# A change to a kernel

A Trainium2 kernel in Tile. Each change is traced through the code before it is run; then its result is given, and at the end why.

## The inputs

From the reference program:

~~~python
D_MODEL = 2048
BATCH = 1
SEQ = 512
DEPTH = 2
N_MIXERS = 4
HEAD_DIM = 128
N_HEADS = D_MODEL // HEAD_DIM
N_KV_HEADS = 4
GROUP = N_HEADS // N_KV_HEADS
INNER = N_HEADS * HEAD_DIM
KV_WIDTH = N_KV_HEADS * HEAD_DIM
IDX_HEADS = 16
IDX_DIM = 64
DSA_TOPK = 256
MOBA_BLOCK = 256
MOBA_TOPK = 3
RET_HEADS = 8
RET_QK_DIM = D_MODEL // RET_HEADS
RET_V_DIM = 2 * RET_QK_DIM
RET_INNER = RET_HEADS * RET_V_DIM
RET_CHUNK = 128
Q_BLOCK = 128
ROPE_THETA = 10000.0
EPS = 1e-6
NEG = -1e30
A_WIDTHS = (INNER, KV_WIDTH, KV_WIDTH, INNER, IDX_HEADS * IDX_DIM, IDX_DIM, IDX_HEADS)
B_WIDTHS = (INNER, KV_WIDTH, KV_WIDTH, INNER)
C_WIDTHS = (RET_HEADS * RET_QK_DIM, RET_HEADS * RET_QK_DIM, RET_INNER, RET_INNER)
D_WIDTHS = (INNER, INNER, INNER, INNER, N_HEADS)
kernel_name = "hybrid_dsa_moba_retnet_fox_trunk"
_drawn_inputs = setup_inputs
def setup_inputs(seed: int = 0) -> dict:
    key = jax.random.key(seed)
    ks = jax.random.split(key, 21)
    nA, nB, nC, nD = (n_layers_of(m) for m in range(N_MIXERS))
    def dense(k, shape, fan_in):
        return jax.random.normal(k, shape, jnp.float32) * fan_in ** -0.5
    def gain(k, shape):
        return 1.0 + 0.02 * jax.random.normal(k, shape, jnp.float32)
    return {
        'x': jax.random.normal(ks[0], (BATCH, SEQ, D_MODEL), jnp.float32),
        'a_norm': gain(ks[1], (nA, D_MODEL)),
        'a_w_in': dense(ks[2], (nA, D_MODEL, sum(A_WIDTHS)), D_MODEL),
        'a_q_norm': gain(ks[3], (nA, HEAD_DIM)),
        'a_k_norm': gain(ks[4], (nA, HEAD_DIM)),
        'a_w_out': dense(ks[5], (nA, INNER, D_MODEL), INNER),
        'b_norm': gain(ks[6], (nB, D_MODEL)),
        'b_w_in': dense(ks[7], (nB, D_MODEL, sum(B_WIDTHS)), D_MODEL),
        'b_q_norm': gain(ks[8], (nB, HEAD_DIM)),
        'b_k_norm': gain(ks[9], (nB, HEAD_DIM)),
        'b_w_out': dense(ks[10], (nB, INNER, D_MODEL), INNER),
        'c_norm': gain(ks[11], (nC, D_MODEL)),
        'c_w_in': dense(ks[12], (nC, D_MODEL, sum(C_WIDTHS)), D_MODEL),
        'c_gn': gain(ks[13], (nC, RET_INNER)),
        'c_w_out': dense(ks[14], (nC, RET_INNER, D_MODEL), RET_INNER),
        'd_norm': gain(ks[15], (nD, D_MODEL)),
        'd_w_in': dense(ks[16], (nD, D_MODEL, sum(D_WIDTHS)), D_MODEL),
        'd_f_bias': jax.random.uniform(ks[17], (nD, N_HEADS), jnp.float32, minval=1.0, maxval=4.0),
        'd_q_norm': gain(ks[18], (nD, HEAD_DIM)),
        'd_k_norm': gain(ks[19], (nD, HEAD_DIM)),
        'd_w_out': dense(ks[20], (nD, INNER, D_MODEL), INNER),
    }
def setup_inputs(seed=0):
    import zlib
    import numpy as np
    out = dict(_drawn_inputs(seed))
    spreads = {}
    factors = {'a_norm': 4.894,
     'a_q_norm': 8.0,
     'a_k_norm': 8.0,
     'b_norm': 8.0,
     'b_q_norm': 8.0,
     'b_k_norm': 8.0}
    for name, (base, spread) in spreads.items():
        noise = np.random.default_rng([zlib.crc32(name.encode()), seed]).standard_normal(out[name].shape)
        drawn = base * np.exp(spread * noise) if base else spread * noise
        out[name] = __import__('jax').numpy.asarray(drawn.astype(out[name].dtype))
    for name, factor in factors.items():
        out[name] = (out[name] * factor).astype(out[name].dtype)
    return out
~~~

## The kernel

This version passes the check below.

~~~python
from contextlib import ExitStack
import numpy as np
import concourse.bass as bass
import concourse.tile as tile
from concourse import mybir
from concourse.masks import make_identity
F32 = mybir.dt.float32
F32R = mybir.dt.float32r
BF = mybir.dt.bfloat16
AF = mybir.ActivationFunctionType
OP = mybir.AluOpType
PSUM = bass.MemoryType.PSUM
DRAM = bass.MemoryType.DRAM
P = 128
T = 512
D = 2048
KT = D // P
NQ = T // P
HEADS = 16
GROUP = 4
IDXH = 16
KEEP = 128
EPS = 1e-6
NEG = -1e30
GONE = -3e38
QOFF = {3: 0, 2: 512, 0: 896, 1: 1024}
KOFF = {0: 0, 1: 512, 3: 896, 2: 1024}
class Tile:
    def __init__(self, name, src, X, done, cols=P, t0=0, single=False):
        self.name, self.src, self.X, self.done, self.cols, self.t0 = name, src, X, done, cols, t0
        self.single = single
        self.raw = [None] * 4
        self.cut = [None] * 4
        self.z = None
class Paced:
    def __init__(self, engine, per_column):
        self.engine, self.per_column, self.until = engine, per_column, 0.0
    def __getattr__(self, name):
        f = getattr(self.engine, name)
        def issue(out, *args, **kw):
            n = int(np.prod(out.shape[1:])) if name != "max" else int(np.prod(args[0].shape[1:]))
            self.until += 0.07 + self.per_column * n
            return f(out, *args, **kw)
        return issue
    def slot(self, t):
        self.until = max(self.until, t)
class Layer:
    def __init__(self, L, w, wo, X, qg, kg):
        self.L, self.w, self.wo, self.X, self.qg, self.kg = L, w, wo, X, qg, kg
        self.q, self.sc, self.g, self.B, self.V, self.K = {}, {}, {}, {}, {}, {}
        self.qslot = {}
        self.head = 0
        self.slot = -10
        self.open = True
def build(tc, a):
    nc = tc.nc
    ctx = ExitStack()
    pool = lambda name, bufs=1, **k: ctx.enter_context(tc.tile_pool(name=name, bufs=bufs, **k))
    cp = pool("const")
    ap = pool("acts")
    bp = pool("branch")
    wp = pool("weights")
    kp = pool("work")
    dp = pool("dram", space=DRAM)
    pp = pool("psum", space=PSUM)
    ctx.enter_context(tc.manual_schedule())
    def t512(tag, name, dt=F32, bufs=None, p=None, cols=T):
        return (p or kp).tile([P, cols], dt, tag=tag, name=name, **({"bufs": bufs} if bufs else {}))
    def tmp(name):
        return t512("t", name, bufs=5)
    def small(tag, name, bufs=2):
        return kp.tile([P, NQ], F32, tag=tag, name=name, bufs=bufs)
    def ps(tag, name, bufs):
        return pp.tile([P, T], F32, tag=tag, name=name, bufs=bufs)
    pss = lambda name: ps("s", name, 3)
    psm = lambda name: ps("sm", name, 1)
    units = []
    hooks = {}
    fill = []
    now = [0]
    SPLIT = 2
    def later(k, f):
        hooks.setdefault(now[0] + k, []).append(f)
    def at(slot, f):
        hooks.setdefault(slot, []).append(f)
    SLOT, SPARE = 2.6, 0.5
    dve, gps = Paced(nc.vector, 1.05e-3), Paced(nc.gpsimd, 2.1e-3)
    loads = []
    def plan_loads():
        seen = {}
        for i, (t, q) in enumerate(units):
            key = (t.name, q if t.single else q // 2)
            if key not in seen:
                seen[key] = len(loads)
                loads.append([t, q, 1 if t.single else 2, i])
            loads[seen[key]][3] = i
    RAW = 3
    issued = [0]
    def load(upto, most=99):
        while most and issued[0] < len(loads) and (issued[0] < RAW or loads[issued[0] - RAW][3] <= upto):
            t, q, m, _ = loads[issued[0]]
            raw = wp.tile([P, 4 * m, t.cols], F32, tag="raw", name=f"raw_{t.name}_{q}", bufs=RAW)
            src = t.src.rearrange("p (k n) -> p k n", n=t.cols)
            nc.sync.dma_start(raw, src[:, 4 * q:4 * (q + m)])
            for k in range(m):
                t.raw[q + k] = raw[:, 4 * k:4 * k + 4]
            issued[0] += 1
            most -= 1
    def split(i):
        if i >= len(units):
            return
        t, q = units[i]
        hi = wp.tile([P, 4, t.cols], F32R, tag="whi", name=f"whi_{t.name}_{q}", bufs=3)
        lo = wp.tile([P, 4, t.cols], F32R, tag="wlo", name=f"wlo_{t.name}_{q}", bufs=3)
        r = t.raw[q]
        nc.scalar.copy(hi, r)
        eng = gps if fill else dve
        eng.tensor_tensor(lo, r, hi.bitcast(F32), op=OP.subtract)
        t.cut[q] = (hi, lo)
    def products(i):
        t, q = units[i]
        if q == 0:
            t.z = ps("pj", f"z_{t.name}", 3)
        hi, lo = t.cut[q]
        o = t.z[:t.cols, :T - t.t0]
        for k in range(4):
            kt = 4 * q + k
            xh, xl = (x[:, t.t0:] for x in t.X[kt])
            nc.tensor.matmul(o, lhsT=hi[:, k], rhs=xh, start=kt == 0, stop=False)
            nc.tensor.matmul(o, lhsT=hi[:, k], rhs=xl, start=False, stop=False)
            nc.tensor.matmul(o, lhsT=lo[:, k], rhs=xh, start=False, stop=kt == KT - 1)
        if q == 3:
            t.done(t.z)
    def add(t, quarters=range(4)):
        units.extend((t, q) for q in quarters)
    gains = cp.tile([P, 2 * KT + 4], F32, name="gains")
    ident = cp.tile([P, P], F32, name="ident")
    make_identity(nc, ident)
    ones = cp.tile([P, 1], F32, name="ones")
    dve.memset(ones, 1.0)
    ones_bf = cp.tile([P, 1], BF, name="ones_bf")
    dve.memset(ones_bf, 1.0)
    mhalf = cp.tile([P, NQ], F32, name="mhalf")
    dve.memset(mhalf, -0.5)
    cos = cp.tile([P, T], F32, name="cos")
    sin = cp.tile([P, T], F32, name="sin")
    mask = cp.tile([P, 1280], BF, name="mask")
    def colsum(sq, name):
        t = psm(name)
        for j in range(NQ):
            nc.tensor.matmul(t[:, j:j + 1], lhsT=sq[:, j * P:(j + 1) * P], rhs=ones, start=True, stop=True)
        return t[:, :NQ]
    def bcast(col, name):
        t = psm(name)
        for j in range(NQ):
            nc.tensor.transpose(t[:, j * P:(j + 1) * P], col[:, j:j + 1].to_broadcast([P, P]), ident)
        return t
    def cut_hi(hi, src):
        nc.scalar.copy(hi, src)
    def cut_lo(lo, src, hi):
        dve.tensor_tensor(lo, src, hi.bitcast(F32), op=OP.subtract)
    def layer_stats(Y, ssum):
        L = Y.L
        s = colsum(ssum, f"ss{L}")
        def columns():
            ms = small("ms", f"ms{L}", 1)
            dve.tensor_scalar(ms, s, 1.0 / D, EPS, op0=OP.mult, op1=OP.add)
            Y.rc = small("rc", f"rc{L}", 1)
            gps.tensor_tensor(Y.rc, ms, mhalf, op=OP.pow)
            Y.ce = small("ce", f"ce{L}", 1)
            dve.tensor_scalar(Y.ce, ms, EPS, None, op0=OP.mult)
            Y.cq = small("cq", f"cq{L}", 1)
            dve.tensor_scalar(Y.cq, ms, EPS * P, None, op0=OP.mult)
        def rows():
            b = bcast(Y.rc, f"rb{L}")
            def keep():
                Y.rstd = cp.tile([P, T], F32, tag="rstd", name=f"rstd{L}")
                nc.scalar.copy(Y.rstd, b)
            later(1, keep)
        later(1, columns)
        later(2, rows)
    def rope(z, g, name):
        t1 = tmp(f"t1_{name}")
        t2 = tmp(f"t2_{name}")
        dve.scalar_tensor_tensor(t1, z, g, cos, op0=OP.mult, op1=OP.mult)
        for o, i in ((0, 64), (64, 0)):
            dve.scalar_tensor_tensor(t2[o:o + 64], z[i:i + 64], g[i:i + 64], sin[i:i + 64],
                                           op0=OP.mult, op1=OP.mult)
        (dve if fill else gps).tensor_tensor(t1, t1, t2, op=OP.add)
        return t1
    def square(z, name):
        sq = t512("sq", f"sq_{name}", bufs=1)
        nc.scalar.activation(sq, z, AF.Square)
        return sq
    class Norm:
        def __init__(self, z, name):
            self.name = name
            self.sq = square(z, name)
            self.b = [t512(f"b{i}", f"b{i}_{name}", BF, bufs=1) for i in range(3)]
            nc.scalar.copy(self.b[0], self.sq)
        def middle(self):
            eng = dve if fill else gps
            eng.tensor_tensor(self.sq, self.sq, self.b[0], op=OP.subtract)
            nc.scalar.copy(self.b[1], self.sq)
            eng.tensor_tensor(self.b[2], self.sq, self.b[1], op=OP.subtract)
        def sums(self):
            t = psm(f"cs_{self.name}")
            for j in range(NQ):
                for i in range(3):
                    nc.tensor.matmul(t[:, j:j + 1], lhsT=self.b[i][:, j * P:(j + 1) * P], rhs=ones_bf,
                                     start=i == 0, stop=i == 2)
            return t[:, :NQ]
    def k_tile(Y, g):
        n = f"k{Y.L}_{g}"
        early = Y.L == 0 and g == 1
        v = Layer.__new__(Layer)
        def s1():
            v.n = Norm(v.z, n)
            v.r = rope(v.z, Y.kg, n)
        def s2():
            v.n.middle()
        def s2b():
            v.s = v.n.sums()
        def s3():
            u = small("u", f"u_{n}")
            dve.scalar_tensor_tensor(u, v.s, 1.0 / P, Y.ce, op0=OP.mult, op1=OP.add)
            v.rk = small("rk", f"rk_{n}", 1)
            gps.tensor_tensor(v.rk, u, mhalf, op=OP.pow)
        def s4():
            v.b = bcast(v.rk, f"b_{n}")
        def s5():
            dve.tensor_tensor(v.r, v.r, v.b, op=OP.mult)
            p, th, tl = (bp, "bh15", "bl15") if early else (kp, "kh", "kl")
            kh = t512(th, f"kh_{n}", F32R, p=p)
            kl = t512(tl, f"kl_{n}", F32R, p=p)
            cut_hi(kh, v.r)
            Y.K[g] = (kh, kl)
        def s6():
            cut_lo(Y.K[g][1], v.r, Y.K[g][0])
        def done(z):
            v.z = z
            for k, f in ((1, s1), (2, s2), (3, s2b), (4, s3), (5, s4), (6, s5), (7, s6)):
                later(k, f)
        add(Tile(n, Y.w[16 + g], Y.X, done))
    def v_tile(Y, g):
        n = f"v{Y.L}_{g}"
        early = Y.L == 0 and g == 1
        v = Layer.__new__(Layer)
        def s1():
            v.t = tmp(f"vt_{n}")
            dve.tensor_tensor(v.t, v.z, Y.rstd, op=OP.mult)
        def s2():
            v.p = psm(f"tv_{n}")
            for j in range(NQ):
                nc.tensor.transpose(v.p[:, j * P:(j + 1) * P], v.t[:, j * P:(j + 1) * P], ident)
        def s3():
            p, th, tl = (bp, "bh14", "bl14") if early else (kp, "vh", "vl")
            vh = t512(th, f"vh_{n}", F32R, p=p)
            vl = t512(tl, f"vl_{n}", F32R, p=p)
            cut_hi(vh, v.p)
            cut_lo(vl, v.p, vh)
            Y.V[g] = (vh, vl)
        def done(z):
            v.z = z
            for k, f in ((1, s1), (2, s2), (3, s3)):
                later(k, f)
        add(Tile(n, Y.w[20 + g], Y.X, done))
    def q_tile(Y, h):
        n = f"q{Y.L}_{h}"
        early = Y.L == 0 and h < 4
        v = Layer.__new__(Layer)
        def s1():
            v.n = Norm(v.z, n)
            v.r = rope(v.z, Y.qg, n)
        def s2b():
            v.s = v.n.sums()
        def s2():
            v.n.middle()
            p, th, tl = (bp, f"bh{9 - h}", f"bl{9 - h}") if early else (kp, "qh", "ql")
            qh = t512(th, f"qh_{n}", F32R, p=p)
            ql = t512(tl, f"ql_{n}", F32R, p=p)
            cut_hi(qh, v.r)
            cut_lo(ql, v.r, qh)
            Y.q[h] = (qh, ql)
        def s3():
            u = small("u", f"u_{n}")
            dve.tensor_tensor(u, v.s, Y.cq, op=OP.add)
            sc = small("sc", f"sc_{n}", 6)
            gps.tensor_tensor(sc, u, mhalf, op=OP.pow)
            Y.sc[h] = sc
        def done(z):
            v.z = z
            Y.qslot[h] = now[0]
            for k, f in ((1, s1), (2, s2), (3 + early, s2b), (4 + early, s3)):
                later(k, f)
        add(Tile(n, Y.w[h], Y.X, done))
    def g_tile(Y, h):
        n = f"g{Y.L}_{h}"
        early = Y.L == 0 and h < 4
        v = Layer.__new__(Layer)
        def s1():
            v.gz = tmp(f"gz_{n}")
            dve.tensor_tensor(v.gz, v.z, Y.rstd, op=OP.mult)
            v.th = tmp(f"th_{n}")
            nc.scalar.activation(v.th, v.gz, AF.Tanh, scale=0.5)
        def s2():
            if early:
                u = t512(f"b{'hl'[h % 2]}{11 - h // 2}", f"gu_{n}", p=bp)
            else:
                u = t512("gu", f"gu_{n}", bufs=2)
            dve.scalar_tensor_tensor(u, v.th, 1.0, v.gz, op0=OP.add, op1=OP.mult)
            Y.g[h] = u
        def done(z):
            v.z = z
            later(1, s1)
            later(2, s2)
        add(Tile(n, Y.w[24 + h], Y.X, done))
    QT = (3, 2, 0, 1)
    def attend(Y, h):
        n = f"{Y.L}_{h}"
        qh, ql = Y.q.pop(h)
        kh, kl = Y.K[h // GROUP]
        v = Layer.__new__(Layer)
        banks = [pss(f"s{i}_{n}") for i in range(3)]
        part = {qt: banks[QOFF[qt] // T][:, QOFF[qt] % T:QOFF[qt] % T + (qt + 1) * P] for qt in QT}
        for qt in QT:
            w = (qt + 1) * P
            tok = slice(qt * P, qt * P + P)
            nc.tensor.matmul(part[qt], lhsT=qh[:, tok], rhs=kh[:, :w], start=True, stop=False)
            nc.tensor.matmul(part[qt], lhsT=qh[:, tok], rhs=kl[:, :w], start=False, stop=False)
            nc.tensor.matmul(part[qt], lhsT=ql[:, tok], rhs=kh[:, :w], start=False, stop=True)
        def soft():
            v.S = t512("S", f"S{n}", cols=1280)
            v.sm = small("sm", f"sm{n}", 1)
            sc = Y.sc.pop(h)
            mx = small("mx", f"mx{n}", 1)
            nb = small("nb", f"nb{n}", 1)
            for qt in QT:
                off, w, c = QOFF[qt], (qt + 1) * P, slice(qt, qt + 1)
                s = v.S[:, off:off + w]
                dve.tensor_tensor_reduce(s, part[qt], mask[:, off:off + w], op0=OP.add, op1=OP.max,
                                               scale=1.0, scalar=GONE, accum_out=mx[:, c])
                dve.scalar_tensor_tensor(nb[:, c], mx[:, c], -1.0, sc[:, c], op0=OP.mult, op1=OP.mult)
                nc.scalar.activation(s, s, AF.Exp, bias=nb[:, c], scale=sc[:, c], accum_out=v.sm[:, c])
        def norm():
            ri = small("ri", f"ri{n}", 1)
            dve.reciprocal(ri, v.sm)
            for qt in QT:
                s = v.S[:, QOFF[qt]:QOFF[qt] + (qt + 1) * P]
                dve.tensor_scalar(s, s, ri[:, qt:qt + 1], None, op0=OP.mult)
        def turn():
            v.pb = [pss(f"p{i}_{n}") for i in range(3)]
            v.end = []
            for i, kts in enumerate(((0,), (1, 3), (2,))):
                end = 0
                for kt in kts:
                    for qt in range(kt, NQ):
                        c = KOFF[kt] % T + (qt - kt) * P
                        end = max(end, c + P)
                        nc.tensor.transpose(v.pb[i][:, c:c + P],
                                            v.S[:, QOFF[qt] + kt * P:QOFF[qt] + kt * P + P], ident)
                v.end.append(end)
        def cuts():
            v.ph = t512("ph", f"ph{n}", F32R, cols=1280)
            v.pl = t512("pl", f"pl{n}", F32R, cols=1280)
            for i in range(3):
                o = slice(T * i, T * i + v.end[i])
                cut_hi(v.ph[:, o], v.pb[i][:, :v.end[i]])
                cut_lo(v.pl[:, o], v.pb[i][:, :v.end[i]], v.ph[:, o])
        def pv():
            vh, vl = Y.V[h // GROUP]
            v.o = ps("o", f"o{n}", 1)
            for kt in range(NQ):
                w = T - kt * P
                c = KOFF[kt]
                key = slice(kt * P, kt * P + P)
                for i, (l, r) in enumerate(((vh, v.ph), (vh, v.pl), (vl, v.ph))):
                    nc.tensor.matmul(v.o[:, kt * P:], lhsT=l[:, key], rhs=r[:, c:c + w],
                                     start=kt == 0 and i == 0, stop=kt == NQ - 1 and i == 2)
        def gate():
            v.og = tmp(f"og{n}")
            dve.scalar_tensor_tensor(v.og, v.o, 0.5, Y.g.pop(h), op0=OP.mult, op1=OP.mult)
            bh = t512(f"bh{h}", f"bh{n}", F32R, p=bp)
            cut_hi(bh, v.og)
            bl = t512(f"bl{h}", f"bl{n}", F32R, p=bp)
            Y.B[h] = (bh, bl)
        def rest():
            cut_lo(Y.B[h][1], v.og, Y.B[h][0])
        for k, f in ((1, soft), (2, norm), (3, turn), (4, cuts), (5, pv), (6, gate), (7, rest)):
            later(k, f)
    def maybe_attend(Y):
        h = Y.head
        if h < HEADS and Y.open and h in Y.qslot and now[0] >= Y.qslot[h] + 4 and now[0] >= Y.slot + 4:
            Y.head, Y.slot = h + 1, now[0]
            attend(Y, h)
    def mixer_tiles(Y):
        for h in range(HEADS):
            if h % GROUP == 0:
                k_tile(Y, h // GROUP)
                v_tile(Y, h // GROUP)
            q_tile(Y, h)
            g_tile(Y, h)
    def out_tiles(Y, evac):
        ts = []
        for n in range(KT):
            ts.append(Tile(f"o{Y.L}_{n}", Y.wo[n], Y.B, lambda z, n=n: evac(n, z), single=n < 3))
        for t in ts[:3]:
            add(t, range(3))
        for t in ts[:3]:
            add(t, (3,))
        for t in ts[3:]:
            add(t)
    X0, X1 = {}, {}
    A = Layer(0, a["w_a"], a["w_ao"], X0, gains[:, 32:33], gains[:, 33:34])
    B = Layer(1, a["w_b"], a["w_bo"], X1, gains[:, 34:35], gains[:, 35:36])
    A.open = False
    xs = [t512(f"b{'hl'[kt % 2]}{kt // 2}", f"x{kt}", p=bp) for kt in range(KT)]
    def take(X, kt, x, g, L):
        xh = t512(f"xh{kt}", f"xh{L}_{kt}", F32R, p=ap)
        xl = t512(f"xl{kt}", f"xl{L}_{kt}", F32R, p=ap)
        nc.scalar.activation(xh, x, AF.Copy, scale=g)
        dve.scalar_tensor_tensor(xl, x, g, xh.bitcast(F32), op0=OP.mult, op1=OP.subtract)
        X[kt] = (xh, xl)
    ssum = t512("S", "ssum0", cols=1280)[:, :T]
    def x_square(kt):
        if kt == 0:
            nc.scalar.activation(ssum, xs[kt], AF.Square)
        else:
            sq = square(xs[kt], f"x{kt}")
            gps.tensor_tensor(ssum, ssum, sq, op=OP.add)
    cosi = t512("bh15", "cosi", p=bp)
    sini = t512("bl15", "sini", p=bp)
    KH = t512("bh14", "KH", F32R, p=bp)
    KL = t512("bl14", "KL", F32R, p=bp)
    wi = t512("bh13", "wi", p=bp)
    wc = t512("bl8", "wc", p=bp)[:, :NQ * IDXH].rearrange("p (j h) -> p j h", h=IDXH)
    acc = {qt: t512(tag, f"acc{qt}", p=bp) for qt, tag in ((1, "bl13"), (2, "bh12"), (3, "bl12"))}
    NI = T - P
    def key_tile():
        v = Layer.__new__(Layer)
        def s1():
            v.k2 = tmp("ki2")
            for o, i in ((0, 32), (32, 0)):
                nc.scalar.copy(v.k2[o:o + 32], v.z[i:i + 32])
            nc.scalar.copy(wi[:16], v.z[64:80])
            v.kr = tmp("kir")
            dve.tensor_tensor(v.kr[:64], v.z[:64], cosi[:64], op=OP.mult)
            dve.tensor_tensor(v.k2[:64], v.k2[:64], sini[:64], op=OP.mult)
            dve.tensor_tensor(v.kr[:64], v.kr[:64], v.k2[:64], op=OP.add)
        def s2():
            for o in (0, 64):
                nc.scalar.copy(KH[o:o + 64], v.kr[:64])
            v.t = psm("wt")
            for j in range(1, NQ):
                nc.tensor.transpose(v.t[:, 16 * j:16 * j + 16], wi[:16, j * P:(j + 1) * P], ident[:16, :16])
        def s3():
            for o in (0, 64):
                dve.tensor_tensor(KL[o:o + 64], v.kr[:64], KH[:64].bitcast(F32), op=OP.subtract)
            dve.tensor_copy(wc[:, 1:], v.t[:, 16:64].rearrange("p (j h) -> p j h", h=16))
        def done(z):
            v.z = z
            for k, f in ((1, s1), (2, s2), (3, s3)):
                later(k, f)
        return Tile("idx", a["w_idx"], X0, done, cols=80, single=True)
    def index_tile(j):
        v = Layer.__new__(Layer)
        def s1():
            v.sw = tmp(f"sw{j}")
            for o, i in ((0, 32), (32, 0), (64, 96), (96, 64)):
                nc.scalar.copy(v.sw[o:o + 32, :NI], v.z[i:i + 32, :NI])
            v.r = tmp(f"qir{j}")
            dve.tensor_tensor(v.r[:, :NI], v.z[:, :NI], cosi[:, P:], op=OP.mult)
        def s2():
            dve.tensor_tensor(v.sw[:, :NI], v.sw[:, :NI], sini[:, P:], op=OP.mult)
            gps.tensor_tensor(v.r[:, :NI], v.r[:, :NI], v.sw[:, :NI], op=OP.add)
        def s3():
            v.Q = []
            for b in range(2):
                s = slice(64 * b, 64 * b + 64)
                Q = t512(f"b{'hl'[b]}{11 - j % 2}", f"Q{2 * j + b}", F32R, p=bp)
                nc.scalar.copy(Q[s, :NI], v.r[s, :NI])
                v.Q.append(Q)
        def s4():
            for b in range(2):
                s = slice(64 * b, 64 * b + 64)
                o = slice(64 - 64 * b, 128 - 64 * b)
                dve.tensor_tensor(v.Q[b][o, :NI], v.r[s, :NI], v.Q[b][s, :NI].bitcast(F32),
                                        op=OP.subtract)
        def score(b):
            v.b = {}
            for qt in (3, 2, 1):
                w = (qt + 1) * P
                S = v.b[qt] = pss(f"is{2 * j + b}_{qt}")
                lt = v.Q[b][:, (qt - 1) * P:qt * P]
                nc.tensor.matmul(S[:, :w], lhsT=lt, rhs=KH[:, :w], start=True, stop=False)
                nc.tensor.matmul(S[:, :w], lhsT=lt, rhs=KL[:, :w], start=False, stop=True)
        def gather(b):
            h = 2 * j + b
            for qt in (3, 2, 1):
                w = (qt + 1) * P
                rel = tmp(f"rel{h}_{qt}")
                c = wc[:, qt, h:h + 1]
                nc.scalar.activation(rel[:, :w], v.b[qt][:, :w], AF.Relu)
                if h == 0:
                    dve.tensor_scalar(acc[qt][:, :w], rel[:, :w], c, None, op0=OP.mult)
                else:
                    dve.scalar_tensor_tensor(acc[qt][:, :w], rel[:, :w], c, acc[qt][:, :w],
                                                   op0=OP.mult, op1=OP.add)
        def done(z):
            v.z = z
            for k, f in ((1, s1), (2, s2), (3, s3), (4, s4), (6, lambda: score(0)),
                         (7, lambda: (gather(0), score(1))), (8, lambda: gather(1))):
                later(k, f)
            if j == IDXH // 2 - 1:
                later(8, scale)
        return Tile(f"qi{j}", a["w_a"][40 + j], X0, done, t0=P, single=j == 0)
    m8 = {}
    def scale():
        for qt in (1, 2, 3):
            m8[qt] = t512(f"b{'hlh'[qt - 1]}{5 - qt // 3}", f"m8_{qt}", p=bp)[:, :8]
        c = small("u", "rc2")
        dve.tensor_scalar(c, A.rc, 1.0 / 32, None, op0=OP.mult)
        for qt in (3, 2, 1):
            w = (qt + 1) * P
            s = acc[qt][:, :w]
            dve.scalar_tensor_tensor(c[:, qt:qt + 1], A.rc[:, qt:qt + 1], 1.0, c[:, qt:qt + 1],
                                           op0=OP.mult, op1=OP.mult)
            dve.scalar_tensor_tensor(s, s, c[:, qt:qt + 1], A.rstd[:, :w], op0=OP.mult, op1=OP.mult)
            d = acc[qt][:, qt * P:w]
            gps.affine_select(d, d, pattern=[[-1, P]], base=0, channel_multiplier=1,
                                    compare_op=OP.is_ge, fill=NEG)
        for r in range(KEEP // 8):
            for qt in (3, 2, 1):
                fill.append(lambda qt=qt: best(qt))
            for qt in (3, 2, 1):
                fill.append(lambda qt=qt: strike(qt))
        for qt in (3, 2, 1):
            fill.append(lambda qt=qt: to_mask(qt))
    def best(qt):
        dve.max(m8[qt], acc[qt][:, :(qt + 1) * P])
    def strike(qt):
        s = acc[qt][:, :(qt + 1) * P]
        dve.match_replace(s, m8[qt], s, GONE)
    def to_mask(qt):
        w = (qt + 1) * P
        dve.tensor_scalar(mask[:, QOFF[qt]:QOFF[qt] + w], acc[qt][:, :w], GONE / 2, NEG,
                                op0=OP.is_gt, op1=OP.mult)
        if qt == 1:
            A.open = True
    def causal(qt):
        w = (qt + 1) * P
        m = mask[:, QOFF[qt]:QOFF[qt] + w]
        nc.gpsimd.memset(m, 0.0)
        gps.affine_select(m, m, pattern=[[-1, w]], base=qt * P, channel_multiplier=1,
                                compare_op=OP.is_ge, fill=NEG)
    h1 = dp.tile([KT, P, T], F32, name="h1")
    ssum1 = []
    def residual(src, n, L):
        res = tmp(f"res{L}_{n}")
        nc.sync.dma_start(res, src[n])
        return res
    res = {}
    def evac0(n, z):
        def s1():
            r = res.pop((0, n))
            dve.tensor_tensor(r, z, r, op=OP.add)
            nc.sync.dma_start(h1[n], r)
            take(X1, n, r, gains[:, KT + n:KT + n + 1], 1)
            if n == 0:
                ssum1.append(t512("S", "ssum1", cols=1280)[:, :T])
                nc.scalar.activation(ssum1[0], r, AF.Square)
            else:
                sq = square(r, f"h{n}")
                gps.tensor_tensor(ssum1[0], ssum1[0], sq, op=OP.add)
        later(1, s1)
        if n == KT - 1:
            later(4, lambda: layer_stats(B, ssum1[0]))
    def evac1(n, z):
        def s1():
            r = res.pop((1, n))
            w = T // 2 if n == KT - 1 else T
            for c in range(0, T, w):
                dve.tensor_tensor(r[:, c:c + w], z[:, c:c + w], r[:, c:c + w], op=OP.add)
                nc.sync.dma_start(a["out"][n][:, c:c + w], r[:, c:c + w])
        later(1, s1)
    first = (key_tile(), index_tile(0))
    for q in range(4):
        for t in first:
            add(t, (q,))
    for j in range(1, IDXH // 2):
        add(index_tile(j))
    mixer_tiles(A)
    first_out = len(units)
    out_tiles(A, evac0)
    second = len(units)
    mixer_tiles(B)
    second_out = len(units)
    out_tiles(B, evac1)
    for L, start, src in ((0, first_out, a["xT"]), (1, second_out, h1)):
        for i in range(start, start + 4 * KT):
            t, q = units[i]
            if q == 2:
                n = int(t.name.split("_")[1])
                at(i, lambda n=n, L=L, src=src: res.__setitem__((L, n), residual(src, n, L)))
    for qt in (1, 2, 3):
        at(first_out + 20 + qt, lambda qt=qt: causal(qt))
    for kt in range(KT):
        at(9 + 7 * kt // 4, lambda kt=kt: x_square(kt))
    at(38, lambda: layer_stats(A, ssum))
    plan_loads()
    def load_x(q):
        for kt in range(4 * q, 4 * q + 4):
            nc.sync.dma_start(xs[kt], a["xT"][kt])
    def take_x(q):
        for kt in range(4 * q, 4 * q + 4):
            take(X0, kt, xs[kt], gains[:, kt:kt + 1], 0)
    idle = t512("bh9", "idle", BF, p=bp)
    dve.memset(idle, 0.0)
    cold = ps("o", "cold", 1)
    for _ in range(9):
        nc.tensor.matmul(cold, lhsT=idle[:, :P], rhs=idle, start=True, stop=True)
    load(-1, 1)
    nc.sync.dma_start(gains, a["gains"])
    load_x(0)
    load(-1, 2)
    load_x(1)
    causal(0)
    split(0)
    take_x(0)
    split(1)
    for i in range(len(units)):
        now[0] = i
        dve.slot(i * SLOT)
        gps.slot(i * SLOT)
        if i in (2, 4):
            take_x(i // 2 + 1)
        split(i + SPLIT)
        if i == 0:
            take_x(1)
        if i in (0, 1):
            load(i + SPLIT, 1)
            load_x(i + 2)
        load(i + SPLIT)
        if i == 1:
            for n, t in (("cosi", cosi), ("sini", sini), ("cos", cos), ("sin", sin)):
                nc.sync.dma_start(t, a[n])
        products(i)
        maybe_attend(A if i < second else B)
        pending = hooks.get(i, [])
        while pending:
            pending.pop(0)()
        while fill and dve.until < (i + 1) * SLOT - SPARE:
            fill.pop(0)()
    for i in sorted(k for k in hooks if k >= len(units)):
        now[0] = i
        maybe_attend(B)
        for f in hooks[i]:
            f()
    ctx.close()
def _rope_tables(d, copies):
    inv = 10000.0 ** (-np.arange(0, d, 2, dtype=np.float32) / np.float32(d))
    ang = np.arange(T, dtype=np.float32)[None, :] * inv.astype(np.float32)[:, None]
    c, s = np.cos(ang).astype(np.float32), np.sin(ang).astype(np.float32)
    cos = np.concatenate([c, c] * copies)
    by_source = np.concatenate([s, -s] * copies)
    by_target = np.concatenate([-s, s] * copies)
    return cos, by_source, by_target
def _tiles(w, width=P):
    k, n = w.shape
    return np.ascontiguousarray(
        w.reshape(k // P, P, n // width, width).transpose(2, 1, 0, 3)).reshape(n // width, P, (k // P) * width)
def kernel(**inputs):
    import concourse.bacc as bacc
    from concourse.bass_utils import run_bass_kernel_spmd
    i = {k: np.asarray(v) for k, v in inputs.items()}
    wa = i["a_w_in"][0]
    cos, sin, _ = _rope_tables(128, 1)
    cosi, _, sini = _rope_tables(64, 2)
    gains = np.concatenate([i["a_norm"][0].reshape(KT, P).T, i["b_norm"][0].reshape(KT, P).T,
                            i["a_q_norm"][0][:, None], i["a_k_norm"][0][:, None],
                            i["b_q_norm"][0][:, None], i["b_k_norm"][0][:, None]], axis=1)
    arrays = {
        "xT": np.ascontiguousarray(i["x"][0].T).reshape(KT, P, T),
        "gains": np.ascontiguousarray(gains),
        "w_a": _tiles(wa[:, :6144]),
        "w_idx": _tiles(wa[:, 6144:], 80)[0],
        "w_ao": _tiles(i["a_w_out"][0]),
        "w_b": _tiles(i["b_w_in"][0]),
        "w_bo": _tiles(i["b_w_out"][0]),
        "cos": cos, "sin": sin, "cosi": cosi, "sini": sini,
    }
    nc = bacc.Bacc("TRN2", target_bir_lowering=False, num_devices=1)
    a = {k: nc.dram_tensor(k, v.shape, mybir.dt.from_np(v.dtype), kind="ExternalInput").ap()
         for k, v in arrays.items()}
    a["out"] = nc.dram_tensor("out", (KT, P, T), F32, kind="ExternalOutput").ap()
    with tile.TileContext(nc) as tc:
        build(tc, a)
    r = run_bass_kernel_spmd(nc, [arrays], core_ids=[0])
    out = np.asarray(r.results[0]["out"])
    return np.ascontiguousarray(out.reshape(D, T).T).reshape(1, T, D)
~~~

## The check

Each version is built for the chip and then run in the instruction-level simulator with its race detector on. The run must end, and the outputs must be finite and agree with the reference within bounds. A version can fail by a data race, a semaphore race, a deadlock, NaN or inf, wrong values, a read of memory that it has not written, or a refusal by the build. The simulator fills memory that was never written with NaN and refuses most reads of bytes that still belong to an earlier tile. Tile gives a tile its slot at its first write; tiles of one tag take their slots in the order in which the code first writes them, while other ready work may be reordered; a deadlock over slots is found when the kernel is built.

## Change 1, to the kernel above

~~~diff
--- before.py
+++ after.py
@@ -23,8 +23,10 @@
 EPS = 1e-6
 NEG = -1e30
 GONE = -3e38
-QOFF = {3: 0, 2: 512, 0: 896, 1: 1024}
-KOFF = {0: 0, 1: 512, 3: 896, 2: 1024}
+BASE = {1: 0, 0: 2, 2: 3, 3: 6}
+QOFF = {qt: b * P for qt, b in BASE.items()}
+BANK = {3: (0, 0), 2: (1, 0), 0: (1, 384), 1: (2, 0)}
+BLK = 32
 class Tile:
     def __init__(self, name, src, X, done, cols=P, t0=0, single=False):
         self.name, self.src, self.X, self.done, self.cols, self.t0 = name, src, X, done, cols, t0
@@ -83,7 +85,7 @@
         hooks.setdefault(now[0] + k, []).append(f)
     def at(slot, f):
         hooks.setdefault(slot, []).append(f)
-    SLOT, SPARE = 2.6, 0.5
+    SLOT, SPARE, LAG = 2.6, 0.5, 0.4
     dve, gps = Paced(nc.vector, 1.05e-3), Paced(nc.gpsimd, 2.1e-3)
     loads = []
     def plan_loads():
@@ -114,7 +116,8 @@
         lo = wp.tile([P, 4, t.cols], F32R, tag="wlo", name=f"wlo_{t.name}_{q}", bufs=3)
         r = t.raw[q]
         nc.scalar.copy(hi, r)
-        eng = gps if fill else dve
+        behind = dve.until > (now[0] + LAG) * SLOT and gps.until < now[0] * SLOT + 0.5
+        eng = gps if fill or behind else dve
         eng.tensor_tensor(lo, r, hi.bitcast(F32), op=OP.subtract)
         t.cut[q] = (hi, lo)
     def products(i):
@@ -267,7 +270,7 @@
         add(Tile(n, Y.w[20 + g], Y.X, done))
     def q_tile(Y, h):
         n = f"q{Y.L}_{h}"
-        early = Y.L == 0 and h < 4
+        early = Y.L == 0 and h < 8
         v = Layer.__new__(Layer)
         def s1():
             v.n = Norm(v.z, n)
@@ -276,7 +279,7 @@
             v.s = v.n.sums()
         def s2():
             v.n.middle()
-            p, th, tl = (bp, f"bh{9 - h}", f"bl{9 - h}") if early else (kp, "qh", "ql")
+            p, th, tl = (bp, f"bh{9 - h % 4}", f"bl{9 - h % 4}") if early else (kp, "qh", "ql")
             qh = t512(th, f"qh_{n}", F32R, p=p)
             ql = t512(tl, f"ql_{n}", F32R, p=p)
             cut_hi(qh, v.r)
@@ -296,7 +299,7 @@
         add(Tile(n, Y.w[h], Y.X, done))
     def g_tile(Y, h):
         n = f"g{Y.L}_{h}"
-        early = Y.L == 0 and h < 4
+        early = Y.L == 0 and h < 8
         v = Layer.__new__(Layer)
         def s1():
             v.gz = tmp(f"gz_{n}")
@@ -305,7 +308,7 @@
             nc.scalar.activation(v.th, v.gz, AF.Tanh, scale=0.5)
         def s2():
             if early:
-                u = t512(f"b{'hl'[h % 2]}{11 - h // 2}", f"gu_{n}", p=bp)
+                u = t512(f"b{'hl'[h % 2]}{11 - h % 4 // 2}", f"gu_{n}", p=bp)
             else:
                 u = t512("gu", f"gu_{n}", bufs=2)
             dve.scalar_tensor_tensor(u, v.th, 1.0, v.gz, op0=OP.add, op1=OP.mult)
@@ -322,7 +325,7 @@
         kh, kl = Y.K[h // GROUP]
         v = Layer.__new__(Layer)
         banks = [pss(f"s{i}_{n}") for i in range(3)]
-        part = {qt: banks[QOFF[qt] // T][:, QOFF[qt] % T:QOFF[qt] % T + (qt + 1) * P] for qt in QT}
+        part = {qt: banks[b][:, c:c + (qt + 1) * P] for qt, (b, c) in BANK.items()}
         for qt in QT:
             w = (qt + 1) * P
             tok = slice(qt * P, qt * P + P)
@@ -346,37 +349,36 @@
             ri = small("ri", f"ri{n}", 1)
             dve.reciprocal(ri, v.sm)
             for qt in QT:
-                s = v.S[:, QOFF[qt]:QOFF[qt] + (qt + 1) * P]
-                dve.tensor_scalar(s, s, ri[:, qt:qt + 1], None, op0=OP.mult)
-        def turn():
-            v.pb = [pss(f"p{i}_{n}") for i in range(3)]
-            v.end = []
-            for i, kts in enumerate(((0,), (1, 3), (2,))):
-                end = 0
-                for kt in kts:
-                    for qt in range(kt, NQ):
-                        c = KOFF[kt] % T + (qt - kt) * P
-                        end = max(end, c + P)
-                        nc.tensor.transpose(v.pb[i][:, c:c + P],
-                                            v.S[:, QOFF[qt] + kt * P:QOFF[qt] + kt * P + P], ident)
-                v.end.append(end)
-        def cuts():
-            v.ph = t512("ph", f"ph{n}", F32R, cols=1280)
+                r = v.S[:, QOFF[qt]:QOFF[qt] + (qt + 1) * P]
+                nc.scalar.activation(r, r, AF.Copy, scale=ri[:, qt:qt + 1])
+            v.t = t512("ph", f"pt{n}", cols=1280)
+        def turn(lo, hi):
+            for m in range(lo, hi):
+                i, j = divmod(m, 4)
+                src = v.S[BLK * i:BLK * i + BLK].rearrange("p (t j a) -> p j t a", j=4, a=BLK)[:, j]
+                dst = v.t[BLK * j:BLK * j + BLK].rearrange("p (i t b) -> p i t b", i=4, b=BLK)[:, i]
+                dve.transpose(dst, src)
+        def cut():
+            v.ph = t512("S", f"ph{n}", F32R, cols=1280)
+            cut_hi(v.ph, v.t)
+        def cut2():
             v.pl = t512("pl", f"pl{n}", F32R, cols=1280)
-            for i in range(3):
-                o = slice(T * i, T * i + v.end[i])
-                cut_hi(v.ph[:, o], v.pb[i][:, :v.end[i]])
-                cut_lo(v.pl[:, o], v.pb[i][:, :v.end[i]], v.ph[:, o])
+            cut_lo(v.pl, v.t, v.ph)
         def pv():
             vh, vl = Y.V[h // GROUP]
             v.o = ps("o", f"o{n}", 1)
-            for kt in range(NQ):
-                w = T - kt * P
-                c = KOFF[kt]
+            o = v.o.rearrange("p (q i b) -> p q i b", q=NQ, b=BLK)
+            hi, lo = (x.rearrange("p (i t b) -> p t i b", i=4, b=BLK) for x in (v.ph, v.pl))
+            runs = ((0, slice(0, 3, 2), slice(BASE[0], BASE[2] + 1, 1)),
+                    (0, slice(1, 4, 2), slice(BASE[1], BASE[3] + 1, 6)),
+                    (1, slice(1, 4), slice(BASE[1] + 1, BASE[3] + 2, 3)),
+                    (2, slice(2, 4), slice(BASE[2] + 2, BASE[3] + 3, 3)),
+                    (3, slice(3, 4), slice(BASE[3] + 3, BASE[3] + 4)))
+            for m, (kt, q, t) in enumerate(runs):
                 key = slice(kt * P, kt * P + P)
-                for i, (l, r) in enumerate(((vh, v.ph), (vh, v.pl), (vl, v.ph))):
-                    nc.tensor.matmul(v.o[:, kt * P:], lhsT=l[:, key], rhs=r[:, c:c + w],
-                                     start=kt == 0 and i == 0, stop=kt == NQ - 1 and i == 2)
+                for c, (l, r) in enumerate(((vh, hi), (vh, lo), (vl, hi))):
+                    nc.tensor.matmul(o[:, q], lhsT=l[:, key], rhs=r[:, t],
+                                     start=m == 0 and c == 0, stop=m == 4 and c == 2)
         def gate():
             v.og = tmp(f"og{n}")
             dve.scalar_tensor_tensor(v.og, v.o, 0.5, Y.g.pop(h), op0=OP.mult, op1=OP.mult)
@@ -386,11 +388,12 @@
             Y.B[h] = (bh, bl)
         def rest():
             cut_lo(Y.B[h][1], v.og, Y.B[h][0])
-        for k, f in ((1, soft), (2, norm), (3, turn), (4, cuts), (5, pv), (6, gate), (7, rest)):
+        for k, f in ((1, soft), (2, norm), (2, lambda: turn(0, 5)), (3, lambda: turn(5, 10)),
+                     (4, lambda: turn(10, 16)), (5, cut), (6, cut2), (7, pv), (8, gate), (9, rest)):
             later(k, f)
     def maybe_attend(Y):
         h = Y.head
-        if h < HEADS and Y.open and h in Y.qslot and now[0] >= Y.qslot[h] + 4 and now[0] >= Y.slot + 4:
+        if h < HEADS and Y.open and h in Y.qslot and now[0] >= Y.qslot[h] + 4 and now[0] >= Y.slot + 7:
             Y.head, Y.slot = h + 1, now[0]
             attend(Y, h)
     def mixer_tiles(Y):
~~~

### Trace

1. The hunks in order.
   - Constants: QOFF is now derived from BASE as {1:0, 0:256, 2:384, 3:768}. KOFF goes; BANK and BLK arrive.
   - SLOT line: LAG is added. `split` may choose gps when `behind`.
   - `q_tile`, `g_tile`: `early` becomes h < 8, with tags bh/bl 9-h%4 and b{h,l}{11-h%4//2}.
   - `attend`: score banks come from BANK; normalisation moves to ScalarE; the PSUM transposes become DVE 32x32 transposes into `v.t` (tag "ph"); `ph` takes tag "S"; `pl` is cut whole; `pv` is rewritten over five runs.
   - Hook offsets run to 9, and the attend spacing becomes 7 slots.

2. QOFF widths: qt1 covers 0..256, qt0 256..384, qt2 384..768, qt3 768..1280. They are disjoint and fill 1280. `mask` is written by `causal` and `to_mask` through QOFF, and `soft` reads it through QOFF, so both sides agree. For KOFF, every user lay in `turn` and `pv`, both rewritten. No stale name remains.

3. Score banks: qt3 is bank 0 columns 0..512, qt2 bank 1 0..384, qt0 bank 1 384..512, qt1 bank 2 0..256. In bank 1, qt2 finishes its three matmuls before qt0 starts. The start of qt0 clears the bits of the bank but not the data, as the Trainium skill's PSUM page states, and the qt2 group is closed by then.

4. `turn`: for (i, j), `v.S[32i:32i+32]` viewed as t=10, j=4, a=32 and indexed at j gives [32, 10, 32]. The destination `v.t[32j:32j+32]`, viewed (i t b) with i=4, t=10, b=32, gives [32, 10, 32] contiguous, 320 columns. Does a 3-D operand transpose block by block? Each 32x32 block t: source rows are queries 32i+b, columns keys 32j+a; the result puts key 32j+a on the partition and query b in the column. The Trainium skill says that DVE transposes independent 32x32 blocks, SBUF to SBUF. The 16 calls cover all i and j: 0..5, 5..10, 10..16. All of v.t is written: partitions 32j, columns i*320+t*32+b. The source and destination start in different quadrants, but there is only one input, so the two-input hazard does not arise.

5. Layout check in `pv`: `v.ph.rearrange("p (i t b) -> p t i b")` gives [128, 10, 4, 32], with t the global key block. Block t for qt and kt is BASE[qt]+kt. For kt 0: qt0→2, qt1→0, qt2→3, qt3→6. Run 0: q slice(0,3,2) = {0,2}, t slice(2,4,1) = {2,3}. Match. Run 1: q {1,3}, t slice(0,7,6) = {0,6}. Match. Run 2, kt 1: q {1,2,3}; t slice(1,8,3) = {1,4,7}; wanted 0+1, 3+1, 6+1. Match. Run 3, kt 2: q {2,3}; t slice(5,9,3) = {5,8}; wanted 5, 8. Match. Run 4: q {3}, t 9; wanted 6+3. Match.
   Moving shapes are [128, nq, 4, 32], three free dims beside the partition, steps 32t, 320, 1. The output [128, nq, 4, 32] has q step 128 or 256; 4-D patterns fit. The sizes are 256, 256, 384, 256, 128, all within 512.

6. Accumulation in `pv`: `start` only at m=0, c=0. That matmul writes q {0,2} and clears the bits of the whole bank. Run 1 writes q {1,3} with start False: the bits are clear there, so it overwrites, and its second and third matmuls add. This is the idiom the Trainium skill gives: first_mm only on the first matmul of the bank, disjoint columns later. Would the simulator refuse an overwrite with start False on columns never opened? It follows written-bits, and the bits clear over the zero region, so the write is an overwrite. The passing code's start matmul covered all 512 columns, so this is new, yet the page supports it. `stop` only on the last matmul changes nothing on hardware.

7. Tags. Per attend: "S" gets S at soft (slot+1) and ph at `cut` (slot+5); "ph" gets pt at norm/turn; "pl" gets pl at slot+6. The kp pool has one buffer each. S is last read by turn at slot+4 and ph is written at slot+5, so release comes before. pt is first written by turn at slot+2; its last read is cut_lo at slot+6. The next attend is at least 7 later, its soft at slot+8, which needs ph's release: pv reads at slot+7. Do hooks at +7 precede soft at +8? Yes. The tile call for `v.t` sits in `norm`, after which `turn(0, 5)` first writes it; order holds.
   Is ssum1 in "S" a trouble? evac0 n=0 allocates ssum1 in "S" and uses it until columns are summed at the last out tile +4. Layer 0's last attend must have reached pv by then.

8. Timing of layer 0. Units: idx and qi0 8, qi1..7 28, so mixers start at 36. Mixer tiles are 4*(16*2+8)=160 units, so first_out = 196. The mask is done by `to_mask(1)`, and A.open is set then. From scale at about unit 35+8=43, fill holds 16*6+3=99 items. Per round max (897 columns: 512+384+256=1152) costs 0.07*3+1.21=1.42 and strike the same: 2.84 per round, 45 µs plus 3 masks. Free DVE per slot is under 2.1 of 2.6, with other work taking perhaps half, so about 40 slots, and A.open near 80 to 90. Sixteen attends at spacing 7 take 105 slots: the last about 190 to 195. The last finishes at +9, about 204. `out_tiles` starts at 196 with quarter order: three tiles take q 0..2 (9 units), then q 3 at 205, 206, 207. Quarter 3 needs Y.B[12..15], and products read X[kt] = Y.B[kt] in Python, raising KeyError if missing.

9. Which slot is needed exactly? products(i) at 205 reads B[12] to B[15]; `gate` sets Y.B at attend+8, and `rest` writes bl at attend+9, so attend(15) must have been at or before slot 195 (rest at 204) so that bl is written before the read in program order. Head 15's q unit: group 3 starts at 36+120=156; k, v 8 units, then each head 8; q15 is at 156+8+24=188..191, done at 191. qslot+4 = 195, so attend(15) is at 195 exactly at the earliest. Gate at 203, rest at 204, product at 205. This exact fit shows the design. Head 14 must then be at most 188: q14 done 183, attend ≥187. So head h≥... needs 195-7(15-h): head 0 at ≤ 90. The earliest heads: q0 at 36+8..47, qslot 47. Head 4: q4 done 47+40=87, +4=91; needed ≤118. Since opens late, the chain from head 0 must open by about 90.

10. Why early h < 8: q tiles pile up before the mask opens. Head 4's q tile (s2 at slot 89) uses bh9, sharing with head 0's tile: it waits for attend(0)'s scores to read. If open ≤ 90, attend(0) runs by 90, but q4's s2 writes come at 89: qh in "bh9" is first written by program order at 89, before attend(0) issues. The ring of that tag holds one buffer; a tile whose predecessor's readers are not yet issued has to wait, and it would deadlock if those readers depend on work behind it in an engine's fixed order. So attend(0) at or before 89 in hook order (maybe_attend precedes hooks), i.e. open by 88, is enough for this tag. In the passing version q4 used kp "qh" with a single buffer, q5 at s2 97 needing attend(4), with spacing 4: attend(4) ≤ 97 needs attend(0) ≤ 81. The old code therefore required opening by about slot 80. Its pacing met that.

11. Does the change alter pacing in the fill window? `split` used gps whenever fill, unchanged while fill is non-empty. `norm` and attend do not run before opening. Before filling, `behind` can only shift work off DVE, making `dve.until` no later. So opening is at the same slot or earlier, ≤ about 81.

12. Chain with attend(0) at s ≤ 81: q5 s2 at 97 needs attend(1) = 88; q6 at 105 needs attend(2) = 95; q7 at 113 needs 102. q8 uses kp "qh" alone: q8 done 127, fresh. q9 s2 at 137 needs attend(8): s+56=137 at s=81; and q8's qslot 127+4=131. maybe_attend precedes hooks, so equality suffices. q10 s2 at 145 needs attend(9) by 145: s+63=144. q11 at 153: attend(10) 151. q12: group 3, done 167, s2 169, attend(11) 158. Fine. The g tiles: gu 4 is in bh11, shared with g0; g4's s2 is at unit 88..91 done 91+2=93, and gate(0) at s+8=89. g5 at 101 in bl11: gate(1) s+15=96. g6 109: 103. g7 117: 110. g8, g9 use gu's two buffers; g10 s2 at 149 needs gate(8)=145 at s=81. g11 157: 152. Fits.

13. K and V: K[1] early; K[2] in kp "kh" at first, first written at 36+80+3+6=125; no predecessor in layer 0 except K[0], read by attend(3) at 102. V[2] at 123+3=126 needs pv(3)=102+7=109. K[3] at 165 needs attend(11)=158. V[3] at 166 needs pv(11) at 165. One slot of margin. sc has six buffers: sc at done+5 for early, head 6 at 108 needs soft(0). Head 7 at 116 needs soft(1). Fine.

14. Branch tags: B[h] in bh{h}: gate(6) at s+50=131 writes bh6, freed by q3/q7: attend(7)=130 read q7 (bh6). gate(6) precedes none else. gate(7) s+57 bh7, holding q6, read at 123. Fine. gate(10) writes bh10 after g6, g7 consumed at gate 7. bh11 similar. bh14, bh15: V[1], K[1], last read pv(7). Fine.

15. Layer 1: attend spacing 7, heads every 8 units plus k, v; kp "qh" single. Head spacing 8 or 16 ≥ 7, so each attends at qslot+4, well before the next s2 at +8+2. V turn: v(g) s3 at group start+10, pv(prev) at qslot+4+7. Last q of a group done at e; attend e+4; pv e+11; g done e+4, k done e+8, v done e+12, s3 e+15. K cut at e+14. gu with two buffers: g at e+6, gate at e+12, g two heads later at e+22. Fine. Layer 1 end matches step 9. At group ends, sm, ri with a single buffer: sm first written at +1, read at +2. Fine.

16. SBUF: tile `pt` F32 replaces an F32R of the same size, so no growth. ScalarE Copy with a pointer scale is already used by `take`. `ps` "s" gains slack. `tmp`'s five buffers: og spans slots +8 to +9, as before adjacent. ssum1 in "S" at out unit 205+1=206: ph(15) last read by pv at 202. In order.

17. Forecast: the riskiest access is the accumulating `pv` write to columns opened only by the bank clear, closed by the skill's written-bit rule; the tight slots meet exactly. No fault is found. The remaining doubt is the exact opening slot and the multi-block transpose operand.

Verdict before the run: it passes the check (chance of passing: 77 in 100).

### Result

The version passed the check.

## Why change 1 passed

A near version deadlocked:

~~~text
DeadlockException: Deadlock detected!
Tile gu_g0_6_3528 (needed by I-3529, InstTensorScalarPtr from kernel.py::45) is waiting for a slot of tag 'gu' of pool 'work' (bufs=2); all of that tag's slots are held by gu_g0_4_3004, gu_g0_5_3266.
Tile raw_k0_2_2_3581 (needed by I-3582, InstDMACopy from kernel.py::106) is waiting for a slot of tag 'raw' of pool 'weights' (bufs=3); all of that tag's slots are held by raw_g0_7_0_3389, raw_g0_7_2_3448, raw_k0_2_0_3512.
If the tiles on a line above must be live at the same time, raise bufs= for their tag or give some of them another tag.
  line 699, in kernel: with tile.TileContext(nc) as tc:
~~~

From that version to this one:

~~~diff
--- before.py
+++ after.py
@@ -300,5 +300,5 @@
     def g_tile(Y, h):
         n = f"g{Y.L}_{h}"
-        early = Y.L == 0 and h < 4
+        early = Y.L == 0 and h < 8
         v = Layer.__new__(Layer)
         def s1():
@@ -309,5 +309,5 @@
         def s2():
             if early:
-                u = t512(f"b{'hl'[h % 2]}{11 - h // 2}", f"gu_{n}", p=bp)
+                u = t512(f"b{'hl'[h % 2]}{11 - h % 4 // 2}", f"gu_{n}", p=bp)
             else:
                 u = t512("gu", f"gu_{n}", bufs=2)
~~~

The easiest break was a slot wait over the gate tiles. Attention now issues at least 7 slots apart (`Y.slot + 7`) with `gate` 8 slots after `attend`, so the tiles that `g_tile` makes ahead of their head's attention live longer.

The near version kept `early` in `g_tile` at `h < 4`, so heads 4 and 5 took both buffers of "gu". Head 6's `s2` runs at slot 109. It would need gate(4) by then: attend(4) by 101, so attend(0) by 73. The mask came later. That is the message: `gu_g0_6_3528` waits while `gu_g0_4_3004` and `gu_g0_5_3266` hold the tag. The wait for `raw_k0_2_2_3581` is likely a consequence.

With `h < 8` and `11 - h % 4 // 2`, heads 4 to 7 reuse the branch tags of heads 0 to 3. Head 4 takes bh11 at 93, after gate(0) if attend(0) is at 85 or earlier; head 6 takes bh10 at 109, after gate(2). "gu" starts empty for heads 8 and 9.

Elsewhere the tightest limit is likely head 9's `qh` at 137, after attend(8), so attend(0) by about 81. The passing kernel already needed that: head 5's `qh` at 97 followed attend(4), at least 16 slots after attend(0).

The rule is from the message and the check's slot rule: when all of a tag's slots are held, the first write of its next tile waits for a holder's release, which must be issued first where both stand in one engine's fixed order, as for "gu" here.

The trace in hindsight. Steps 10 to 13 decided it: step 10 drew the limit 81 from the passing kernel's head 5, step 11 carried it over, and steps 12 and 13 checked the "gu", "qh", K and V tags against it. Step 8 is false in "897 columns": the three widths, 512+384+256, make 1152, the total it then uses. Its "A.open near 80 to 90" was a guess, which step 11 replaced; the near version's stall and this pass put attend(0) at 74 to about 81, so the mask opened at 73 to about 80 and the guess was late but for its start. The pass settles, in the simulator, the multi-block `dve.transpose` and the `pv` columns first written with `start` false; on a chip both are not run.

To carry over. When attention is spaced further apart or its gate comes later, recompute for every tag filled ahead of it the slot of the next write and the slot of the hook that releases the holder, including the tags whose head limit did not change.
